# A change to a kernel

A Trainium2 kernel in raw Bass. Each change is traced through the code before it is run; then its result is given, and at the end why.

## The inputs

From the reference program:

~~~python
D_MODEL = 1024
BATCH = 1
SEQ = 256
DEPTH = 2
HEAD_DIM = 64
MIX_WIDTH = D_MODEL
N_HEADS_A = (MIX_WIDTH // 2) // (2 * HEAD_DIM)
DV_A = 2 * HEAD_DIM
N_HEADS_B = (MIX_WIDTH // 2) // HEAD_DIM
DILATED_PATTERNS = ((128, 1), (512, 4), (2048, 16))
N_HEADS_C = (MIX_WIDTH // 2) // HEAD_DIM
MOBA_BLOCK = 256
MOBA_TOPK = 3
MOBA_Q_CHUNK = 16
N_HEADS_D = (MIX_WIDTH // 2) // HEAD_DIM
FORGET_BIAS_INIT = 4.0
Q_BLOCK = 128
NUM_BUCKETS = 32
MAX_DISTANCE = 128
N_BIAS_HEADS = max(N_HEADS_A + N_HEADS_B, N_HEADS_C)
D_FF = -(-8 * D_MODEL // (3 * 256)) * 256
LN_EPS = 1e-5
DEEPNORM_ALPHA = (2 * DEPTH) ** 0.25
DEEPNORM_BETA = (8 * DEPTH) ** -0.25
ATTN_SCALE = HEAD_DIM ** -0.5
AB_SIZES = [N_HEADS_A * 2 * HEAD_DIM, N_HEADS_A * 2 * HEAD_DIM, N_HEADS_A * DV_A,
            N_HEADS_B * HEAD_DIM, N_HEADS_B * HEAD_DIM, N_HEADS_B * HEAD_DIM]
CD_SIZES = [N_HEADS_C * HEAD_DIM] * 3 + [N_HEADS_D * HEAD_DIM] * 3 + [N_HEADS_D]
IN_AB = sum(AB_SIZES)
NA_KH = 8
def setup_inputs(seed=0):
    out = dict(first_inputs(seed))
    for name, value in second_inputs(seed + 1).items():
        if name != "x":
            out[name + "_2"] = value
    return out
def setup_inputs(seed=0):
    import zlib
    import numpy as np
    out = dict(_drawn_inputs(seed))
    spreads = {}
    factors = {'b_ada': 3.955,
     'diff_subln_g': 8.0,
     'forget_b': 32.056,
     'b_ada_2': 2.797,
     'norm_g_2': 8.0,
     'qk_norm_g_2': 8.0,
     'na_rpb_2': 8.0,
     'wa_sink_2': 8.0}
    for name, (base, spread) in spreads.items():
        noise = np.random.default_rng([zlib.crc32(name.encode()), seed]).standard_normal(out[name].shape)
        drawn = base * np.exp(spread * noise) if base else spread * noise
        out[name] = jnp.asarray(drawn.astype(out[name].dtype))
    for name, factor in factors.items():
        out[name] = (out[name] * factor).astype(out[name].dtype)
    return out
~~~

## The kernel

This version passes the check below. Parts that the changes do not touch are left out, as marked.

~~~python
from contextlib import ExitStack
import numpy as np
import concourse.bass as bass
from concourse import mybir
F32 = mybir.dt.float32
F32R = mybir.dt.float32r
ALU = mybir.AluOpType
ACT = mybir.ActivationFunctionType
AX = mybir.AxisListType
P = 128
D = 1024
NT = D // P
T = 256
DFF = 2816
NF = DFF // P
DEPTH = 2
HD = 64
CW = 256
KC = 8
PIECE = 2
SPLIT = 4
RAW = 4
ALPHA = (2 * DEPTH) ** 0.25
LN_EPS, NORM_EPS = 1e-5, 1e-6
SCALE = HD ** -0.5
LAMBDA_INIT = 0.8 - 0.6
NA_H = 8
RPB_H, RPB_W = 15, 31
NEG = -1e30
BIAS_L = 384
AW = 512
AK = KC * CW // AW
AG = KC // AK
N_T5 = 20
NA_ROWS, NA_WIDTH = 7, 128
NA_LINE = 2 * NA_H * NA_ROWS * NA_WIDTH
# ... lines 37 to 83 left out
    def __init__(self, sem, credit=0):
        self.sem, self.total, self.credit = sem, credit, credit
    def take(self, n):
        at = self.total
        self.total += n
        return at
class At:
    def __init__(self, reg, u, unroll, n):
        self.reg, self.u, self.unroll, self.n = reg, u, unroll, n
    def __call__(self, f):
        first = f(self.u)
        if self.reg is None:
            return first
        steps = [f(self.u + self.unroll * k) for k in range(self.n)]
        by = steps[1] - steps[0]
        assert all(b - a == by for a, b in zip(steps, steps[1:])), steps
        return self.reg * by + first if by else first
def each(eng, lo, hi, unroll, body, chain=None, links=0):
    for s in range(lo, hi):
        body(At(None, s, 1, 1))
class Chain:
    def __init__(self, eng, sem):
        self.eng, self.sem, self.k, self.reg, self.per = eng, sem, 0, None, 0
    def enter(self, reg, per):
        self.reg, self.per, self.start = reg, per, self.k
    def leave(self, n):
        assert self.k - self.start == self.per, (self.k - self.start, self.per)
        self.k, self.reg = self.start + n * self.per, None
    def mark(self, ins):
        self.k += 1
        ins.then_inc(self.sem, 1)
        return self.k
    def wait(self, k):
        self.eng.wait_ge(self.sem, self.reg * self.per + k if self.reg is not None else k)
    def link(self, ins):
        self.wait(self.mark(ins))
class Chunk:
    def __init__(self, n, kind, weight, k0, kt, c0, cw, order):
        self.n, self.kind, self.weight = n, kind, weight
        self.k0, self.kt, self.c0, self.cw, self.order = k0, kt, c0, cw, order
        self.pieces = []
class Piece:
    def __init__(self, g, chunk, k0, kt):
        self.g, self.chunk, self.k0, self.kt = g, chunk, k0, kt
class Stage:
    def __init__(self, kind, *, ada=None, bias=None, bias_in=None, chunks=None, diff=None,
                 first=None, gain=None, gain_b=None, gate=None, groups=None, h_wait=None, half=None, hidden=None,
                 hi=None, host=None, items=None, koff=None, ktile=None, last_ln=None, layer=None, hosted=None,
                 mm=None, n=None, name=None, nblk=None, need=None, normed=None, o_wait=None, out=None, pairs=None,
                 q_in=None, qoff=None, qtile=None, ready=None, rmm=None, ro=None, root=None, rows=None, sums=None, scale=None,
                 shift=None, silu=None, sink=None, sq=None, steps=None, take=None, unroll=None, vblk=None,
# ... lines 135 to 139 left out
        self.last_ln, self.layer, self.hosted, self.mm, self.n = last_ln, layer, hosted, mm, n
        self.name, self.nblk, self.need, self.normed, self.o_wait, self.out = name, nblk, need, normed, o_wait, out
        self.pairs, self.q_in, self.qoff, self.qtile, self.ready = pairs, q_in, qoff, qtile, ready
        self.rmm, self.ro, self.root, self.rows, self.sums, self.scale = rmm, ro, root, rows, sums, scale
        self.shift, self.silu, self.sink, self.sq, self.steps = shift, silu, sink, sq, steps
        self.take, self.unroll, self.vblk, self.vcol, self.vrow = take, unroll, vblk, vcol, vrow
        self.vw, self.what, self.x, self.x_out, self.a32 = vw, what, x, x_out, a32
        self.halves, self.sub = halves, sub
class Group:
    def __init__(self, n, tally, done):
        self.n, self.tally, self.done = n, tally, done
class Item:
    def __init__(self, what, chunk, grp, host, n):
        self.what, self.chunk, self.grp, self.host, self.n = what, chunk, grp, host, n
class Rows:
    def __init__(self, chunks, host, grp):
        self.chunks, self.host, self.grp = chunks, host, grp
class Half:
    def __init__(self, n, p, qt, nb, q, k, qoff, koff, vblk, vcol, vw, vrow, bias, sink, diff, out):
        self.n, self.p, self.qt, self.nb, self.q, self.k = n, p, qt, nb, q, k
        self.qoff, self.koff, self.vblk, self.vcol, self.vw, self.vrow = qoff, koff, vblk, vcol, vw, vrow
        self.bias, self.sink, self.diff, self.out = bias, sink, diff, out
        self.units = 1 if diff else 2
        self.slots = 2 if nb == 4 else 1
class Step:
    def __init__(self, g, u, host, gg, ug):
        self.g, self.u, self.host, self.gg, self.ug = g, u, host, gg, ug
def build(nc, a, c, out):
    ctx = ExitStack()
    with ctx:
        _build(nc, ctx, a, c, out)
def _build(nc, ctx, a, c, out):
    def sem(name):
        return ctx.enter_context(nc.semaphore(name))
    def sb(name, shape, dt=F32):
        return ctx.enter_context(nc.sbuf_tensor(name, shape, dt))
    X = sb("X", [P, NT, 2 * T])
    HH = sb("H_hi", [P, NT, 2 * T], F32R)
    HL = sb("H_lo", [P, NT, 2 * T], F32R)
    RAWS = sb("raw_weights", [P, RAW, KC * CW])
    WH = sb("weight_hi", [P, SPLIT, PIECE * CW], F32R)
    WL = sb("weight_lo", [P, SPLIT, PIECE * CW], F32R)
    T1 = sb("tmp1", [P, 2, 2 * T])
    T2 = sb("tmp2", [P, 2, 2 * T])
    RB = sb("rstd", [P, 2 * T])
    ident = sb("ident", [P, P])
    ones = sb("ones", [P, P])
    head_cols = sb("head_cols", [P, 50])
    rotate = sb("rotate", [P, P])
    SILU_C = sb("silu_c", [P, 24])
    C_COLS = sb("c_cols", [P, 24])
    B1 = sb("b_ada_cols", [P, 2, 48])
    B2 = sb("b_ada2_cols", [P, 2, 72])
    G_COLS = sb("gain_cols", [P, 112])
    E_COLS = sb("head_gain_cols", [P, 9])
    AD = [sb("ada0", [P, 48, 1]), sb("ada1", [P, 48, 1]), sb("ada2", [P, 72, 2]), sb("ada3", [P, 72, 2])]
    GS = sb("gain_scale", [P, NT, 2])
    ACC = sb("ada_partial", [P, 2, 2, AW])
    EPS = sb("eps", [P, 2])
    SINK = sb("sink", [P, 16])
    LAM = sb("lam", [P, 8])
    FB = sb("forget_bias", [8, 1])
    NSINK = sb("neg_sink", [P, 16])
    MX = sb("max_part", [P, 4])
    MM = sb("max_all", [P, 4])
    NM = sb("neg_max", [P, 4])
    DS = sb("sink_less_max", [P, 4])
    RS = sb("row_sum", [P, 4])
    ES = sb("sink_exp", [P, 4])
    RI = sb("row_scale", [P, 4])
    base = (nc.sbuf_base + 63) // 64 * 64
    used = {"at": base}
    def region(name, shape, dt=F32, at=None):
        size = 4 * int(np.prod(shape[1:]))
        if at is None:
            at = used["at"]
            used["at"] = at + (size + 31) // 32 * 32
        return nc.alloc_sbuf_tensor_at(name, shape, dt, offset=at)
    AH = region("hidden_hi", [P, NF, 2 * T], F32R)
    AL = region("hidden_lo", [P, NF, 2 * T], F32R)
    used["at"] = base
    QB = region("q", [P, 8, 2 * T])
    KB = region("k", [P, 8, 2 * T])
    VB = region("v", [P, 4 * 640])
    PR = region("probs", [P, 4, 512])
    PT = region("probs_turned", [P, 4, 4, P])
    BT = region("bias", [P, 4096])
    o_at = used["at"]
    OF = region("o_diff", [P, 4, T])
    COS = region("cos", [P, T], at=o_at)
    SIN = region("sin", [P, T], at=o_at + 4 * T)
    dup = [region(f"dup{k}", [P, P], at=o_at + 8 * T + 4 * P * k) for k in range(2)]
    CAUSAL = region("causal", [P, T])
    NEIGH = region("neighbour", [P, T])
    WINDOW = region("window", [P, 2, T])
    assert used["at"] <= nc.sbuf_usable_end and base + 2 * NF * 2 * T * 4 <= nc.sbuf_usable_end
    used["at"] = base
    XIN = region("x_rows", [P, 2, D])
    CIN = region("ctx_rows", [P, 2, D])
    ROWS = [region(f"rows{k}", [n, P]) for k, n in enumerate((120, 72, 72, 112, 9))]
    ONEHOT = region("onehot", [32, BIAS_L])
    TABLE = region("table", [32, N_T5])
    T5MASK = region("t5_mask", [N_T5, BIAS_L])
    T5ROW = region("t5_rows", [N_T5, BIAS_L])
    RPB = region("rpb_rows", [NA_H, 2, NA_ROWS, NA_WIDTH])
    LROW = region("lambda_rows", [P, 4, HD])
    LPROD = region("lambda_prod", [P, 2, HD])
    assert used["at"] <= nc.sbuf_usable_end
    OUTR = XIN
    HEAD_ROWS = PR[0:26, :, :].rearrange("p j n -> p (j n)")
    FD = PR[0:8, 0, 0:T]
    FD_ABS = PR[0:8, 0, T:2 * T]
    FD_MIN = PR[0:8, 1, 0:T]
    FD_ONE = PT[0:8, 0, 0:2, :]
    CUM = BT[0:8, 8 * T:9 * T]
    NCUM = BT[0:8, 9 * T:10 * T]
    NEGSEL = BT[0:8, 10 * T:10 * T + 8 * P].rearrange("h (a p) -> h a p", a=8)
    BANK = [ctx.enter_context(nc.psum_tensor(f"bank{b}", [P, 512], F32)) for b in range(8)]
    PAIR = [(BANK[0], BANK[1]), (BANK[2], BANK[3])]
    B_T, B_STAT, B_ADA = (BANK[4], BANK[5]), BANK[6], BANK[7]
    B_O = (BANK[6], BANK[7])
    t5_dram = nc.dram_tensor("t5_skew", (T5_COPIES, N_T5, BIAS_L), F32, kind="Internal").ap()
    na_lines = nc.dram_tensor("na_lines", (2 * NA_H, NA_ROWS * NA_WIDTH), F32, kind="Internal").ap()
    na_dram = nc.dram_tensor("na_skew", (64, NA_LINE), F32, kind="Internal").ap()
# ... lines 264 to 272 left out
    TURN_BANKS = (3, 4, 5, 6, 1, 0, 3, 4)
# ... lines 274 to 296 left out
    sub_sq, sub_mm, sub_rt = sem("sub_sq"), sem("sub_mm"), sem("sub_root")
# ... lines 298 to 301 left out
    CHUNKS, PIECES, GROUPS, ADA = [], [], [], []
    W = {"ada": [a["w_ada"][0], a["w_ada"][1], a["w_ada_2"][0], a["w_ada_2"][1]]}
    counts = {"a": 0, "f": 0}
    def view(w):
        return w.rearrange("(t p) n -> p t n", p=P)
    def chunk(kind, w, k0, kt, c0, cw=CW, order=None):
        ch = Chunk(len(CHUNKS), kind, w, k0, kt, c0, cw, order)
        CHUNKS.append(ch)
        if kind == "g":
            for k in range(0, kt, PIECE):
                pc = Piece(len(PIECES), ch, k, min(PIECE, kt - k))
                PIECES.append(pc)
                ch.pieces.append(pc)
        else:
            ch.raw_order = counts[kind]
            counts[kind] += 1
        return ch
    def group(engine):
        tally = ev_act if engine == "act" else ev_dve
        g = Group(n=len(GROUPS), tally=tally, done=tally.take(1) + 1)
        GROUPS.append(g)
        return g
    ada_at = {"m": 0, "c": 0}
    ADA_CHUNKS = [24, 24, 36, 36]
    def ada_chunk():
        m, k = ada_at["m"], ada_at["c"]
        ch = chunk("a", view(W["ada"][m]), AK * (k % AG), AK, AW * (k // AG), AW, order=(m, k // AG))
        ADA.append(ch)
        ada_at["c"] += 1
        if ada_at["c"] == ADA_CHUNKS[m]:
            ada_at.update(m=m + 1, c=0)
        return ch
    PLAN = []
    state = {"q_in": 0, "normed": None, "hosted": 0}
    def add(kind, **k):
        now = dict(h_wait=h_ready.total, o_wait=o_done.total, x=x_ready.total,
                   bias_in=bias_in.total, last_ln=False)
        PLAN.append(Stage(kind, **{**now, **k}))
        return PLAN[-1]
    def ada_run(n):
        add("ada", chunks=[ada_chunk() for _ in range(n)], hosted=len(ADA))
    def need(ada, last):
        n = sum(ADA_CHUNKS[:ada]) + D // CW * (last + 1)
        assert n <= len(ADA), (n, len(ADA))
        return n // AG
    def mod(kind, ada, shift, scale, n, gain=None, gain_b=None, last_ln=False):
        s = add(kind, ada=ada, shift=shift, scale=scale, n=n, gain=gain, gain_b=gain_b, last_ln=last_ln,
                need=None if last_ln else need(ada, max(shift, scale)))
        if kind != "mod":
            s.x = x_ready.total
            s.stat_in, s.stat = stat_in.take(8), stat_mm.take(8)
            s.rstd = rstd_sq.take(1)
            if kind == "ln":
                s.mean, s.cen = mean_mm.take(1), centred.take(8)
        if kind == "ln":
            s.x_out = x_ready.take(1)
        if not last_ln:
            s.src = mod_src.take(8) if kind != "mod" else None
            s.hi, s.t2, s.h = (t.take(8) for t in (mod_hi, mod_t2, h_ready))
    def ffn(w_in, w_out, n, ada, gate, half, hosted, first):
        steps, host = [], hosted
        for s in range(NF // 2):
            g = chunk("g", view(w_in), 0, KC, CW * s)
# ... lines 365 to 368 left out
            ready=act_ready.take(11), host=host)
        groups = []
        for m in range(4):
            cs = [chunk("g", view(w_out), k, min(KC, NF - k), CW * m) for k in range(0, NF, KC)]
            groups.append(Rows(chunks=cs, host=ada_chunk() if host and m < 3 else None,
                               grp=group("dve")))
        add("proj", n=n, groups=groups, ada=ada, gate=gate, half=half, hidden=True, first=first,
            ready=act_ready.total, x_out=x_ready.take(1),
            need=need(ada, gate))
    def w_out(w, n, ada, gate, first, hosted):
        groups = [Rows(chunks=[chunk("g", view(w), 0, KC, CW * m)], host=ada_chunk() if m < hosted else None,
                       grp=group("dve")) for m in range(4)]
        add("proj", n=n, groups=groups, ada=ada, gate=gate, half=False, hidden=False, first=first,
            ready=o_done.total, x_out=x_ready.take(1),
            need=need(ada, gate))
    def qkv(w, items, n, hosted, q_n, layer):
        st = add("qkv", n=n, items=[], ready=h_ready.total, first=n == T, layer=layer)
        for c0, what in items:
            if what[0] == "forget":
                st.items.append(Item(what=what, chunk=chunk("f", view(w), 0, KC, c0, 8), grp=None, host=None, n=n))
            else:
                ch = chunk("g", view(w), 0, KC, c0)
                host = ada_chunk() if len(st.items) < hosted else None
                st.items.append(Item(what=what, chunk=ch, grp=group("act"), host=host,
                                     n=q_n if what[0] == "q" else n))
        st.done = ev_act.total
        st.hosted = len(ADA)
        state.update(q_in=st.done, normed=None, hosted=st.hosted)
    def heads(qtile, ktile, vcol, out, bias, sink=None, diff=False, nblk=lambda qt: 4, qoff=0, koff=0, vblk=0,
              vrow=640, vw=P):
        return [Half(n=0, p=p, qt=qt, nb=nblk(qt), q=qtile(p), k=ktile(p), qoff=qoff, koff=koff, vblk=vblk,
                     vcol=vcol(p), vw=vw, vrow=vrow, bias=bias and (lambda hh, p=p, qt=qt: bias(p, hh, qt)),
                     sink=None if sink is None else sink(p), diff=diff, out=out(p))
                for p in range(4) for qt in range(2)]
    def attention(halves, sub=None):
        s = add("attn", halves=halves, sub=sub, **state)
        s.bias_in = bias_in.total
        for n, h in enumerate(halves):
            h.n = n
            h.u, h.ex = scores.take(2), exp_done.take(2)
            h.mx, h.sc = nmax.take(1), scaled.take(1)
            h.sk = sink_done.take(1) if h.sink is not None else None
            h.pb = probs.take(h.units)
            h.second = second.take(1) if h.diff else None
            h.pv = pv_done.take(1)
            h.o = o_done.take(1) if h.qt else o_done.total
        for n, h in enumerate(halves):
            h.tu, h.cp = turned.take(h.slots), copied.take(h.slots)
            if sub and n == sub[1]:
                s.sub_cp = copied.take(2)
        at = 0
        for h in halves:
            h.pt = at
            at += h.slots
    def causal_heads(q, k, vcol, out_tile, bias, diff=False):
        return heads(lambda p: q + p, lambda p: k + p, lambda p: vcol + P * p, lambda p: out_tile + p, bias,
                     diff=diff, nblk=lambda qt: qt + 1, vrow=D)
    def t5(h0):
        def bias(p, hh, qt):
            at = T * h0(p, hh) + (P if qt == 0 else 0)
            return BT[:, at:at + P * (qt + 1)]
        return bias
# ... lines 431 to 437 left out
    add("bias", what="t5", rows=(0, 12), take=bias_in.take(16 * 9))
    attention(causal_heads(0, 0, 0, 0, t5(lambda p, hh: p), diff=True)
              + causal_heads(4, 4, 512, 4, t5(lambda p, hh: 4 + 2 * p + hh)), sub=(10, 11, 12))
    w_out(a["w_o"][0], T, 0, 2, True, 4)
    mod("ln", 0, 3, 4, T, gain=0, gain_b=32)
    ffn(a["w_ffn_in"][0], a["w_ffn_out"][0], T, 0, 5, False, True, True)
    mod("ln", 1, 0, 1, T, gain=8, gain_b=40)
    qkv(a["w_in_cd"][0],
# ... lines 446 to 451 left out
    FORGET = PLAN[-1].halves[8:]
    w_out(a["w_o"][1], T, 1, 2, True, 3)
    mod("ln", 1, 3, 4, T, gain=16, gain_b=48)
    ffn(a["w_ffn_in"][1], a["w_ffn_out"][1], T, 1, 5, False, True, True)
    mod("ln", 1, 0, 0, T, gain=24, gain_b=56, last_ln=True)
    for l in range(DEPTH):
        last = l == DEPTH - 1
        n = 2 * T
        mod("rms", 2 + l, 0, 1, n, gain=64 + 24 * l)
        ffn(a["w_ffn_up_2"][l, 0], a["w_ffn_down_2"][l, 0], n, 2 + l, 2, True, True, False)
        mod("rms", 2 + l, 3, 4, n, gain=64 + 24 * l + 8)
        qkv(a["w_in_2"][l],
            [(0, ("q", 0)), (256, ("q", 2)), (512, ("q", 4)), (768, ("q", 6)), (1024, ("k", 0)),
             (1280, ("k", 2)), (1536, ("v", 0)), (1792, ("v", 256)), (2048, ("kv",))], n, 8, T if last else n, 2 + l)
        add("bias", what="na", layer=l, take=bias_in.take(16 * 39))
        tiles = [(i, 2 * T) for i in (12, 8, 9, 10, 11)] + [(i, T if last else n) for i in (4, 5, 6, 7, 0, 1, 2, 3)]
        add("qk_norm", layer=l, items=tiles, sq=qn_sq.take(13), sums=qn_sums.take(13), mm=qn_mm.take(13),
            root=qn_root.take(1), out=qn_out.take(13), rmm=rope_mm.take(7), ro=rope_out.take(7),
            q_in=state["q_in"], bias_in=bias_in.total)
        state["normed"] = (qn_out.total, rope_out.total)
        halves = heads(lambda p: p, lambda p: p, lambda p: P * p, lambda p: p,
                       lambda p, hh, qt: BT[:, 512 * (2 * p + hh) + T * qt:512 * (2 * p + hh) + T * qt + T])
        halves += heads(lambda p: 4 + p, lambda p: 5 + p // 2, lambda p: 512 + HD * (p // 2), lambda p: 4 + p,
                        lambda p, hh, qt: WINDOW[:, qt, :], sink=lambda p: 8 * l + 2 * p, vw=HD)
        if not last:
            one = dict(nblk=lambda qt: 2, qoff=T, koff=T, vblk=2, bias=None)
            halves += heads(lambda p: p, lambda p: p, lambda p: P * p, lambda p: p, **one)
# ... lines 479 to 483 left out
        mod("rms", 2 + l, 6, 7, n2, gain=64 + 24 * l + 16)
        ffn(a["w_ffn_up_2"][l, 1], a["w_ffn_down_2"][l, 1], n2, 2 + l, 8, True, not last, False)
    add("finish")
    assert len(ADA) == sum(ADA_CHUNKS), len(ADA)
    def raw_ap(n, kt, cw):
        return RAWS[:, n % RAW, 0:kt * cw].rearrange("p (t n) -> p t n", t=kt)
    def wait_landed(eng, at, f):
        eng.wait_ge(landed[f(at.u).n % RAW], at(lambda s: 16 * (f(s).n // RAW + 1)))
    def wait_split(eng, at, f):
        eng.wait_ge(lo_done[f(at.u).g % 2], at(lambda s: f(s).g // 2 + 1))
    def split_low(eng, at, f):
        p = f(at.u)
        ch = p.chunk
        eng.wait_ge(hi_done, at(lambda s: f(s).g + 1))
        eng.tensor_tensor(WL[:, p.g % SPLIT, 0:p.kt * CW].rearrange("p (t n) -> p t n", n=CW),
                          raw_ap(ch.n, ch.kt, CW)[:, p.k0:p.k0 + p.kt, :],
                          WH[:, p.g % SPLIT, 0:p.kt * CW].rearrange("p (t n) -> p t n", n=CW).bitcast(F32),
                          ALU.subtract).then_inc(lo_done[p.g % 2], 1)
    def ahead(at, f, split, late):
        p = f(at.u)
        if p.g + SPLIT >= len(PIECES):
            return
        if PIECES[p.g + SPLIT].chunk.n - p.chunk.n > RAW:
            late.append(p.g + SPLIT)
        else:
            split(at, lambda s: PIECES[f(s).g + SPLIT])
    def wait_slot(eng, at, f):
        if f(at.u).n < RAW:
            return
        before = lambda s: CHUNKS[f(s).n - RAW]
        if before(at.u).kind == "g":
            wait_split(eng, at, lambda s: before(s).pieces[-2])
            if at.reg is not None:
                eng.sem_inc(sp_waited, 1)
            wait_split(eng, at, lambda s: before(s).pieces[-1])
        else:
            eng.wait_ge(ada_used if before(at.u).kind == "a" else forget_used,
                        at(lambda s: before(s).raw_order + 1))
        if at.reg is not None:
            eng.sem_inc(sp_waited, 1)
    def unroll(s):
        return 4 if s.host else 2
    act_waited, pool_waited, sp_waited = sem("act_waited"), sem("pool_waited"), sem("sp_waited")
    def wait_apart(eng, on, value, count):
        eng.wait_ge(on, value)
        eng.sem_inc(count, 1)
# ... lines 530 to 532 left out
        def load(at, f):
            ch = f(at.u)
            wait_slot(sp, at, f)
            src = ch.weight[:, ch.k0:ch.k0 + ch.kt, bass.ds(at(lambda s: f(s).c0), ch.cw)]
            sp.dma_start(raw_ap(ch.n, ch.kt, ch.cw), src).then_inc(landed[ch.n % RAW], 16)
        def load_one(ch):
            load(At(None, 0, 1, 1), lambda s: ch)
        def ffn_in(s):
            def step(at):
                load(at, lambda k: s.steps[k].g)
                if s.host:
                    load(at, lambda k: s.steps[k].host)
                load(at, lambda k: s.steps[k].u)
            step(At(None, 0, 1, 1))
            step(At(None, 1, 1, 1))
            each(sp, 2, 10, unroll(s), step)
            step(At(None, 10, 1, 1))
# ... lines 550 to 577 left out
        for s, after in zip(PLAN, PLAN[1:] + [None]):
# ... lines 579 to 602 left out
        def const(dst, src):
            pool.dma_start(dst, src).then_inc(const_in, 16)
# ... lines 605 to 628 left out
        def low(s):
            def tile(at):
                par = at.u % 2
                t = at(lambda k: k)
                pool.wait_ge(mod_hi.sem, at(lambda k: s.hi + k + 1))
                pool.wait_ge(mod_t2.sem, at(lambda k: s.t2 + k + 1))
                pool.tensor_tensor(HL[:, bass.ds(t, 1), 0:s.n], T2[:, par:par + 1, 0:s.n],
                                   HH[:, bass.ds(t, 1), 0:s.n].bitcast(F32), ALU.subtract
                                   ).then_inc(h_ready.sem, 1)
            each(pool, 0, 8, 2, tile)
        def ffn_in(s):
            def step(at):
                t = at(lambda k: 2 * k)
                pool.wait_ge(act_hi.sem, at(lambda k: s.hi + k + 1))
                pool.tensor_tensor(AL[:, bass.ds(t, 2), 0:s.n], T2[:, :, 0:s.n],
                                   AH[:, bass.ds(t, 2), 0:s.n].bitcast(F32), ALU.subtract
                                   ).then_inc(act_ready.sem, 1)
            each(pool, 0, 10, unroll(s), step)
            step(At(None, 10, 1, 1))
# ... lines 648 to 662 left out
    def _(pe):
        closed, one = {"at": 0}, At(None, 0, 1, 1)
        def mm(o, w, x, start, stop):
            return pe.matmul(o, w, x, start=start, stop=stop, skip_group_check=True)
        def product(o, kt, wh, wl, xh, xl, start, stop):
            mm(o, wh, xh, start, False)
            mm(o, wh, xl, False, False)
            return mm(o, wl, xh, False, stop)
        def ada(at, f):
            close(f(at.u).raw_order)
        def close(a):
            while closed["at"] < a // AG:
                sum_rows(closed["at"])
                closed["at"] += 1
        def sum_rows(g):
            nv = 1 if ADA[AG * g].order[0] < 2 else 2
            pe.wait_ge(ada_used, AG * (g + 1))
            if g > 0:
                pe.wait_ge(ada_out, g)
            for j in range(AW // P):
                for v in range(nv):
                    ins = mm(B_ADA[:, j * nv + v:j * nv + v + 1],
                             ACC[:, g % 2, v, j * P:(j + 1) * P], ones[:, 0:1], True, True)
            ins.then_inc(ada_sum, 1)
        def wait_bank(at, f):
            g = f(at.u)
            if g.n >= 2:
                before = lambda s: GROUPS[f(s).n - 2]
                pe.wait_ge(before(at.u).tally.sem, at(lambda s: before(s).done))
        def features(at, f, grp, kt_all, k_base, xh, xl, n, width=2, left=None, ready=None):
            ch = f(at.u)
# ... lines 694 to 708 left out
        def tokens(ch, grp, n, col, cw, bank_of, at_col):
            def part(wh, wl, k, kk):
                for tt in range(n // P):
                    o = bank_of(tt)[:, at_col(tt):at_col(tt) + cw]
                    first = kk == 0 and at_col(tt) == 0
                    h, lo = HH[:, kk, tt * P:(tt + 1) * P], HL[:, kk, tt * P:(tt + 1) * P]
                    mm(o, h, wh[:, k, col:col + cw], first, False)
                    mm(o, h, wl[:, k, col:col + cw], False, False)
                    ins = mm(o, lo, wh[:, k, col:col + cw], False, kk == KC - 1)
                return ins
            return part
        def modulated(last):
            return lambda kk: pe.wait_ge(h_ready.sem, last - NT + kk + 1)
        def qkv(s):
            for it in s.items:
                ch, grp = it.chunk, it.grp
                ready = modulated(s.ready) if it is s.items[0] else None
                if it.what[0] == "forget":
                    wait_landed(pe, one, lambda _: ch)
                    w = raw_ap(ch.n, KC, 8)
                    for k in range(KC):
                        mm(B_STAT[0:8, 0:T], w[:, k, :], HH[:, k, 0:T].bitcast(F32), k == 0, False)
                        ins = mm(B_STAT[0:8, 0:T], w[:, k, :], HL[:, k, 0:T].bitcast(F32), False, k == KC - 1)
                    ins.then_inc(forget_used, 1)
                    continue
# ... lines 734 to 743 left out
                if it.host:
                    ada(one, lambda _: it.host)
            if s.hosted:
                close(s.hosted)
        def ffn_in(s):
            def step(at, ready=None):
                wait_bank(at, lambda k: s.steps[k].gg)
                features(at, lambda k: s.steps[k].g, s.steps[at.u].gg, KC, 0, HH, HL, s.n, ready=ready)
                if s.host:
                    ada(at, lambda k: s.steps[k].host)
                wait_bank(at, lambda k: s.steps[k].ug)
                features(at, lambda k: s.steps[k].u, s.steps[at.u].ug, KC, 0, HH, HL, s.n)
            step(At(None, 0, 1, 1), modulated(s.h_wait))
            each(pe, 1, 11, unroll(s), step)
        def proj(s, norm):
            xh, xl, kt = (AH, AL, NF) if s.hidden else (HH, HL, NT)
            if not s.hidden:
                pe.wait_ge(o_done.sem, s.ready)
            def hidden(kk):
                if kk % 2 == 0:
                    pe.wait_ge(act_ready.sem, s.ready - NF // 2 + kk // 2 + 1)
            def two(at):
                for b in range(2):
                    grp = lambda k: s.groups[2 * k + b]
                    wait_bank(at, lambda k: grp(k).grp)
                    for j in range(len(grp(0).chunks)):
                        features(at, lambda k: grp(k).chunks[j], grp(at.u).grp, kt, KC * j, xh, xl, s.n,
                                 ready=hidden if s.hidden and at.u == 0 and b == 0 else None)
                    if grp(at.u).host:
                        ada(at, lambda k: grp(k).host)
                    if b or at.u:
                        sums(norm, 2 * at.u + b - 1, s.groups[2 * at.u + b - 1].grp.done)
            for k in range(2):
                two(At(None, k, 1, 1))
        def setup():
            pe.wait_ge(rows_in, 16 * 14)
            at = 0
            for r in ROWS:
                n = r.shape[0]
                ins = pe.transpose(BANK[0][:, at:at + n], r[:, :], ident[0:n, 0:n])
                at += n
            ins.then_inc(setup_mm, 1)
            pe.wait_ge(const_in, 16 * 9)
            mm(BANK[2][0:N_T5, 0:BIAS_L], TABLE[:, :], ONEHOT[:, :], True, True).then_inc(setup_mm, 1)
            pe.wait_ge(tokens_in, 32)
            for i, b in enumerate(TURN_BANKS):
# ... lines 790 to 792 left out
                for t in range(2):
                    for q in range(2):
                        ins = pe.transpose(BANK[b][:, T * t + P * q:T * t + P * q + P],
                                           src[:, q, P * (2 * k + t):P * (2 * k + t + 1)], ident[:, :])
                ins.then_inc(setup_mm, 1)
        def sums(s, m, done=None):
            for t in (2 * m, 2 * m + 1):
                if s.kind == "ln":
                    if done:
                        pe.wait_ge(ev_dve.sem, done)
                    ins = mm(B_STAT[:, 0:s.n], ones[:, :], X[:, t, 0:s.n], t == 0, t == NT - 1)
                    if t == NT - 1:
                        ins.then_inc(mean_mm.sem, 1)
                elif s.kind == "rms":
                    squares(s, t, B_STAT)
        def squares(s, t, bank):
            pe.wait_ge(stat_in.sem, s.stat_in + t + 1)
            mm(bank[:, 0:s.n], ones[:, :], T1[:, t % 2, 0:s.n], t == 0, t == NT - 1).then_inc(stat_mm.sem, 1)
        def stats(s, before):
            pe.wait_ge(x_ready.sem, s.x)
            for m in range(3 if before.kind == "proj" else 0, 4):
                sums(s, m)
            if s.kind == "ln":
                for t in range(NT):
                    squares(s, t, B_T[0])
        def qk_norm(s):
            for i, (t, w) in enumerate(s.items):
                pe.wait_ge(qn_sq.sem, s.sq + i + 1)
                mm(B_STAT[0:26, 0:w], head_cols[:, 24 - 2 * t:50 - 2 * t], T1[:, i % 2, 0:w], i == 0, i == 12
                   ).then_inc(qn_sums.sem, 1)
            pe.wait_ge(bias_in.sem, s.bias_in)
            pe.wait_ge(qn_rstd, s.layer + 1)
            for i, (t, w) in enumerate(s.items):
                if i >= 2:
                    pe.wait_ge(qn_out.sem, s.out + i - 1)
                mm(B_T[i % 2][:, 0:w], HEAD_ROWS[:, P * t:P * t + P], RB[0:26, 0:w], True, True).then_inc(qn_mm.sem, 1)
            for r in range(5):
                pe.wait_ge(qn_out.sem, s.out + (1, 6, 7, 8, 9)[r])
                if r >= 2:
                    pe.wait_ge(rope_out.sem, s.ro + r - 1)
                src = QB[:, 3 + r, 0:T] if r else KB[:, 4, 0:T]
                mm(BANK[2 + r % 2][:, 0:T], rotate[:, :], src, True, True).then_inc(rope_mm.sem, 1)
            pe.wait_ge(rope_out.sem, s.ro + 1)
            for kv in range(2):
                mm(BANK[kv][:, :], dup[kv][:, :], KB[:, 4, :], True, True).then_inc(rope_mm.sem, 1)
        def attn(s):
            def score(h):
                nk, at = P * h.nb, h.qoff + P * h.qt
                forget = h in FORGET
                if h is FORGET[0]:
                    pe.wait_ge(fg_cum, 2)
                    pe.wait_ge(fg_sel, 16)
                pe.wait_ge(exp_done.sem, h.ex - 2)
                for hh in range(2):
                    half = slice(HD * hh, HD * hh + HD)
                    o = BANK[2 * (h.n % 2) + hh]
                    ins = mm(o[:, 0:nk], QB[half, h.q, at:at + P], KB[half, h.k, h.koff:h.koff + nk], True,
                             not forget)
                    if forget:
                        sel = NEGSEL[:, 2 * h.p + hh, :]
                        mm(o[:, 0:nk], sel, CUM[:, 0:nk], False, False)
                        for b in range(h.nb):
                            ins = mm(o[:, P * b:P * b + P], NCUM[:, P * h.qt:P * h.qt + P], sel, False, b == h.nb - 1)
                    ins.then_inc(scores.sem, 1)
            def turn(h):
                for k in range(h.slots):
                    bank = B_T[h.cp % 2 if k == 0 else (h.cp + 1) % 2]
                    pe.wait_ge(copied.sem, h.cp + k - 1)
                    col = 0
                    for hh in range(h.units) if h.slots == 1 else (k,):
                        pe.wait_ge(probs.sem, h.pb + hh + 1)
                        for b in range(h.nb):
                            ins = pe.transpose(bank[:, col:col + P], PR[:, 2 * (h.n % 2) + hh, P * b:P * b + P],
                                               ident[:, :])
                            col += P
                    ins.then_inc(turned.sem, 1)
            def values(h, pair):
                vb = VB[:, 0:4 * 640 if h.vrow == 640 else 2 * h.vrow].rearrange("p (b n) -> p b n", n=h.vrow)
                pe.wait_ge(copied.sem, h.cp + h.slots)
                if h.qt == 0:
                    pe.wait_ge(o_done.sem, h.o - 1)
                o = B_O[pair % 2][:, P * h.qt:P * h.qt + P]
                for b in range(h.nb):
                    for hh in range(h.units):
                        pt = PT[:, (h.pt + hh) % 4, b, :] if h.slots == 2 else PT[:, h.pt % 4, hh * h.nb + b, :]
                        vc = h.vcol + (HD * hh if h.vw == P and not h.diff else 0)
                        w = P if h.diff else HD
                        ins = mm(o if h.diff else o[HD * hh:HD * hh + HD, :], vb[:, h.vblk + b, vc:vc + w], pt,
                                 b == 0, b == h.nb - 1)
                ins.then_inc(pv_done.sem, 1)
            def sub_sums():
                for j in range(2):
                    pe.wait_ge(sub_sq, j + 1)
                    pe.wait_ge(copied.sem, s.sub_cp + j - 1)
                    mm(B_T[(s.sub_cp + j) % 2][:, :], ones[:, :], T1[:, j, :], True, True).then_inc(sub_mm, 1)
            pe.wait_ge(ev_act.sem, s.q_in)
            if s.normed:
                pe.wait_ge(qn_out.sem, s.normed[0])
                pe.wait_ge(rope_out.sem, s.normed[1])
            pe.wait_ge(ada_out, s.hosted // AG)
            hs = s.halves
            score(hs[0])
            score(hs[1])
            for i, h in enumerate(hs):
                if i + 2 < len(hs):
                    score(hs[i + 2])
                turn(h)
                if i:
                    values(hs[i - 1], (i - 1) // 2)
                if s.sub and i == s.sub[1]:
                    sub_sums()
            values(hs[-1], (len(hs) - 1) // 2)
        def finish(s):
            pe.wait_ge(x_ready.sem, s.x)
            for b in range(4):
                q, f0 = b // 2, 4 * (b % 2)
                for t in range(4):
                    ins = pe.transpose(BANK[b][:, P * t:P * t + P], X[:, f0 + t, P * q:P * q + P], ident[:, :])
                ins.then_inc(out_mm, 1)
        for before, s, after in zip([None] + PLAN, PLAN, PLAN[1:] + [None]):
            if s.kind == "setup":
                setup()
            elif s.kind == "ada":
                for ch in s.chunks:
                    ada(one, lambda _, ch=ch: ch)
                close(s.hosted)
            elif s.kind in ("ln", "rms"):
                stats(s, before)
            elif s.kind == "qkv":
                qkv(s)
            elif s.kind == "ffn_in":
                ffn_in(s)
            elif s.kind == "proj":
                proj(s, after)
# ... lines 927 to 933 left out
    def _(act):
# ... lines 935 to 937 left out
        def split(at, f):
            p = f(at.u)
            ch = p.chunk
            wait_landed(act, at, lambda s: f(s).chunk)
            act.wait_ge(piece_used.sem, at(lambda s: f(s).g + 1))
            act.activation(WH[:, p.g % SPLIT, 0:p.kt * CW].rearrange("p (t n) -> p t n", n=CW),
                           raw_ap(ch.n, ch.kt, CW)[:, p.k0:p.k0 + p.kt, :], ACT.Copy).then_inc(hi_done, 1)
        def flush():
            while late:
                g = late.pop(0)
                split(one, lambda _: PIECES[g])
        def used(at, f):
            act.wait_ge(piece_used.sem, at(lambda s: f(s).g + SPLIT + 1))
        def rows(dst, src):
            act.dma_start(dst, src).then_inc(rows_in, 16)
        def setup():
# ... lines 954 to 956 left out
            rows(ROWS[0][24:120, :], a["b_ada"].rearrange("l (t p) -> (l t) p", p=P))
            rows(ident[:, :], c["ident"])
            rows(ones[:, :], c["ones"])
            for l in range(2):
                rows(ROWS[1 + l][:, :], a["b_ada_2"][l].rearrange("(t p) -> t p", p=P))
# ... lines 962 to 982 left out
        def square(s, t):
            act.wait_ge(stat_mm.sem, s.stat + t - 1)
            act.activation(T1[:, t % 2, 0:s.n], X[:, t, 0:s.n], ACT.Square).then_inc(stat_in.sem, 1)
        def squares(s, m, done):
            if s.kind == "rms":
                act.wait_ge(ev_dve.sem, done)
                for t in (2 * m, 2 * m + 1):
                    square(s, t)
        def stats(s, before):
            act.wait_ge(x_ready.sem, s.x)
            for t in range(6 if s.kind == "rms" and before.kind == "proj" else 0, NT):
                if s.kind == "ln":
                    act.wait_ge(centred.sem, s.cen + t + 1)
                square(s, t)
            act.wait_ge(stat_mm.sem, s.stat + NT)
            bank, eps = (B_T[0], EPS[:, 0:1]) if s.kind == "ln" else (B_STAT, EPS[:, 1:2])
            act.activation(RB[:, 0:s.n], bank[:, 0:s.n], ACT.Sqrt, bias=eps, scale=1.0 / D).then_inc(rstd_sq.sem, 1)
        def modulate(s):
# ... lines 1001 to 1016 left out
        def qkv(s):
            if s.layer == 0:
                act.wait_ge(skew_out, 48)
            for it in s.items:
# ... lines 1021 to 1046 left out
            def hidden_hi(at):
                t = at(lambda k: 2 * k)
                wait_apart(act, act32.sem, at(lambda k: s.a32 + k + 1), act_waited)
                act.activation(AH[:, bass.ds(t, 2), 0:n], T2[:, :, 0:n], ACT.Copy).then_inc(act_hi.sem, 1)
# ... lines 1051 to 1065 left out
        def proj(s, norm):
            for m, g in enumerate(s.groups):
                for ch in g.chunks:
                    for p in ch.pieces:
                        ahead(one, lambda _: p, split, late)
                    if m and ch is g.chunks[0]:
                        squares(norm, m - 1, s.groups[m - 1].grp.done)
        def forget_logs():
            act.wait_ge(forget_used, 1)
            act.activation(FD, B_STAT[0:8, 0:T], ACT.Identity, bias=FB[:, 0:1]).then_inc(fg_x, 1)
            act.wait_ge(fg_abs, 1)
            chain.link(act.activation(FD_ABS, FD_ABS, ACT.Exp, scale=-1.0))
            act.activation(FD_ABS, FD_ABS, ACT.Ln, bias=1.0).then_inc(fg_exp, 1)
        def qk_norm(s):
            act.wait_ge(ev_act.sem, s.q_in)
            for i, (t, w) in enumerate(s.items):
                if i >= 2:
                    act.wait_ge(qn_sums.sem, s.sums + i - 1)
                src = QB[:, t, 0:w] if t < 8 else KB[:, t - 8, 0:w]
                act.activation(T1[:, i % 2, 0:w], src, ACT.Square).then_inc(qn_sq.sem, 1)
            act.wait_ge(qn_sums.sem, s.sums + 13)
            act.activation(RB[0:26, :], B_STAT[0:26, :], ACT.Sqrt, bias=EPS[0:26, 1:2], scale=1.0 / HD
                           ).then_inc(qn_root.sem, 1)
        def attn(s):
            hs = s.halves
            def exp(h):
                first = 2 * (h.n % 2)
                act.wait_ge(nmax.sem, h.mx + 1)
                if h.n >= 2:
                    before = hs[h.n - 2]
                    act.wait_ge(turned.sem, before.tu + before.slots)
                if h.sink is not None:
                    act.activation(ES[:, first:first + 2], DS[:, first:first + 2], ACT.Exp).then_inc(sink_done.sem, 1)
                for hh in range(2):
                    j, nk = first + hh, P * h.nb
                    act.activation(PR[:, j, 0:nk], BANK[j][:, 0:nk], ACT.Exp, bias=NM[:, j:j + 1],
                                   accum_out=RS[:, j:j + 1]).then_inc(exp_done.sem, 1)
            def copy(h):
                for k in range(h.slots):
                    nb = h.nb if h.slots == 2 else h.units * h.nb
                    slot = h.pt + k
                    act.wait_ge(turned.sem, h.tu + k + 1)
                    if slot >= 4:
                        reader = [g for g in hs if g.pt <= slot - 4 < g.pt + g.slots][0]
                        act.wait_ge(pv_done.sem, reader.pv + 1)
                    bank = B_T[(h.cp + k) % 2]
                    act.activation(PT[:, slot % 4, 0:nb, :], bank[:, 0:P * nb].rearrange("p (b n) -> p b n", n=P),
                                   ACT.Copy).then_inc(copied.sem, 1)
            def sub_squares():
                for j in range(2):
                    act.wait_ge(o_done.sem, hs[4 * j + 3].o + 1)
                    act.activation(T1[:, j, :].rearrange("p (t n) -> p t n", t=2), OF[:, 2 * j:2 * j + 2, :], ACT.Square
                                   ).then_inc(sub_sq, 1)
            def sub_roots():
                for j in range(2):
                    act.wait_ge(sub_mm, j + 1)
                    ins = act.activation(T2[:, j, :], B_T[(s.sub_cp + j) % 2][:, :], ACT.Sqrt, bias=EPS[:, 0:1],
                                         scale=1.0 / P)
                    ins.then_inc(copied.sem, 1)
                act.wait_ge(copied.sem, s.sub_cp + 2)
                act.sem_inc(sub_rt, 1)
            exp(hs[0])
            for i, h in enumerate(hs):
                if i + 1 < len(hs):
                    exp(hs[i + 1])
                copy(h)
                if s.sub and i == s.sub[0]:
                    sub_squares()
                if s.sub and i == s.sub[1]:
                    sub_roots()
        for before, s, after in zip([None] + PLAN, PLAN, PLAN[1:] + [None]):
# ... lines 1137 to 1160 left out
    def _(dve):
# ... lines 1162 to 1165 left out
        def split(at, f):
            split_low(dve, at, f)
        def flush():
            while late:
                g = late.pop(0)
                split(one, lambda _: PIECES[g])
        def used(at, f):
            dve.wait_ge(piece_used.sem, at(lambda s: f(s).g + SPLIT + 1))
# ... lines 1174 to 1197 left out
        def ahead_of(at, f, host=None):
            n = len(f(at.u).pieces)
            for i in range(n):
                ahead(at, lambda k: f(k).pieces[i], split, late)
                if host:
                    ada(at, host, i, n)
        def close(a):
            while closed["read"] < a // AG:
                columns(closed["read"])
                closed["read"] += 1
        def columns(g):
            m, at = ADA[AG * g].order
            nv, n = 1 if m < 2 else 2, AW // P
            bias = (B1 if m < 2 else B2)[:, m % 2, :]
            dve.wait_ge(ada_sum, g + 1)
            b = bias[:, n * at:n * at + n]
            if nv == 2:
                b = b[:, :, None].broadcast_to([P, n, 2])
                o, i = AD[m][:, n * at:n * at + n, :], B_ADA[:, 0:2 * n].rearrange("p (c v) -> p c v", v=2)
            else:
                o, i = AD[m][:, n * at:n * at + n, 0], B_ADA[:, 0:n]
            dve.tensor_tensor(o, i, b, ALU.add).then_inc(ada_out, 1)
# ... lines 1220 to 1242 left out
        def lambdas():
            dve.wait_ge(setup_mm, 2)
            dve.tensor_tensor(T5ROW[:, :], BANK[2][0:N_T5, 0:BIAS_L], T5MASK[:, :], ALU.add).then_inc(t5_rows, 1)
            pairs = LROW[:, :, :].rearrange("p (a b) d -> p a b d", b=2)
            chain.link(dve.tensor_tensor(LPROD[:, :, :], pairs[:, :, 0, :], pairs[:, :, 1, :], ALU.mult))
            dve.tensor_reduce(LAM[:, 0:2], LPROD[:, :, :], AX.X, ALU.add).then_inc(lam_sum, 1)
            dve.wait_ge(lam_exp, 1)
            ins = dve.scalar_tensor_tensor(out=LAM[:, 4:5], in0=LAM[:, 3:4], scalar=LAMBDA_INIT, in1=LAM[:, 2:3],
                                           op0=ALU.subtract, op1=ALU.subtract)
            chain.link(ins)
            dve.sem_inc(region_free, 1)
            dve.wait_ge(setup_act, 8)
        def flat(ap):
            return ap.rearrange("p o n -> p (o n)")
# ... lines 1257 to 1302 left out
            def step(at):
                ahead_of(at, lambda k: s.steps[k].g, (lambda k: s.steps[k].host) if s.host else None)
                ahead_of(at, lambda k: s.steps[k].u)
                used(at, lambda k: s.steps[k].u.pieces[-1])
                dve.wait_ge(silu_g.sem, at(lambda k: s.silu + k + 1))
                dve.wait_ge(act_ready.sem, at(lambda k: s.ready + k))
                pair = PAIR[s.steps[at.u].ug.n % 2]
                for j in range(2):
                    ins = dve.tensor_tensor(T2[:, j, 0:n], T1[:, j, 0:n], pair[j][:, 0:n], ALU.mult)
                ins.then_inc(act32.sem, 1)
                dve.wait_ge(act32.sem, at(lambda k: s.a32 + k + 1))
                dve.sem_inc(ev_dve.sem, 1)
# ... lines 1315 to 1349 left out
        def sub_norm():
            dve.wait_ge(sub_rt, 1)
            for j in range(2):
                o, r = OF[:, 2 * j:2 * j + 2, :], T2[:, j, :].rearrange("p (t n) -> p t n", t=2)
                chain.link(dve.reciprocal(r, r))
                chain.link(dve.scalar_tensor_tensor(out=o, in0=o, scalar=E_COLS[:, 0:1], in1=r, op0=ALU.mult,
                                                    op1=ALU.mult))
                chain.link(dve.tensor_copy(HH[:, 2 * j:2 * j + 2, 0:T], o))
                chain.link(dve.tensor_tensor(HL[:, 2 * j:2 * j + 2, 0:T], o,
                                             HH[:, 2 * j:2 * j + 2, 0:T].bitcast(F32), ALU.subtract))
# ... lines 1360 to 1372 left out
        def qk_norm(s):
# ... lines 1374 to 1378 left out
            for i, (t, w) in enumerate(s.items):
                x = QB[:, t, 0:w] if t < 8 else KB[:, t - 8, 0:w]
                k = 1 + 4 * s.layer + (0 if t < 4 else 2 if t < 8 else 1 if t < 12 else 3)
                dve.wait_ge(qn_mm.sem, s.mm + i + 1)
                dve.scalar_tensor_tensor(out=x, in0=x, scalar=E_COLS[:, k:k + 1], in1=B_T[i % 2][:, 0:w],
                                         op0=ALU.mult, op1=ALU.mult).then_inc(qn_out.sem, 1)
# ... lines 1385 to 1451 left out
            def join(h):
                first, nk = 2 * (h.n % 2), P * h.nb
                dve.wait_ge(second.sem, h.second + 1)
                dve.scalar_tensor_tensor(out=PR[:, first, 0:nk], in0=PR[:, first, 0:nk], scalar=RI[:, first:first + 1],
                                         in1=PR[:, first + 1, 0:nk], op0=ALU.mult, op1=ALU.add).then_inc(probs.sem, 1)
            def take(h, pair):
                o = B_O[pair % 2][:, 0:T]
                dve.wait_ge(pv_done.sem, h.pv + 1)
                if h.diff:
                    dve.tensor_copy(OF[:, h.out, :], o).then_inc(o_done.sem, 1)
                else:
                    hi, lo = HH[:, h.out, h.qoff:h.qoff + T], HL[:, h.out, h.qoff:h.qoff + T]
                    chain.link(dve.tensor_copy(hi, o))
                    dve.tensor_tensor(lo, o, hi.bitcast(F32), ALU.subtract).then_inc(o_done.sem, 1)
# ... lines 1466 to 1512 left out
_INS = ["x", "c", "rel_bias", "w_ada", "b_ada", "ln_g", "ln_b", "w_in_ab", "diff_lambda", "diff_subln_g",
        "w_in_cd", "forget_b", "w_o", "w_ffn_in", "w_ffn_out", "c_2", "ctx_2", "c_ctx_2", "w_ada_2", "b_ada_2",
        "norm_g_2", "w_ffn_up_2", "w_ffn_down_2", "w_in_2", "w_out_2", "qk_norm_g_2", "na_rpb_2", "wa_sink_2"]
def kernel(**inputs):
# ... lines 1517 to 1520 left out
    for name in _INS:
        v = np.ascontiguousarray(inputs[name])
        arrays[f"in_{name}_dram"] = v
        a[name] = nc.dram_tensor(f"in_{name}_dram", v.shape, mybir.dt.from_np(v.dtype), kind="ExternalInput").ap()
    for name, v in shape_constants().items():
        v = np.ascontiguousarray(v, dtype=np.float32)
        arrays[f"const_{name}_dram"] = v
        c[name] = nc.dram_tensor(f"const_{name}_dram", v.shape, F32, kind="ExternalInput").ap()
    out = nc.dram_tensor("out_0_dram", (1, T, D), F32, kind="ExternalOutput").ap()
# ... lines 1530 to 1533 left out
~~~

## The check

Each version is built for the chip and then run in the instruction-level simulator with its race detector on. The run must end, and the outputs must be finite and agree with the reference within bounds. A version can fail by a data race, a semaphore race, a deadlock, NaN or inf, wrong values, a read of memory that it has not written, or a refusal by the build. The simulator fills memory that was never written with NaN and refuses most reads of bytes that still belong to an earlier tile.

## Change 1, to the kernel above

~~~diff
--- before.py
+++ after.py
@@ -332,7 +332,7 @@
             ada_at.update(m=m + 1, c=0)
         return ch
     PLAN = []
-    state = {"q_in": 0, "normed": None, "hosted": 0}
+    state = {"q_in": 0, "normed": None, "hosted": 0, "layer": 0}
     def add(kind, **k):
         now = dict(h_wait=h_ready.total, o_wait=o_done.total, x=x_ready.total,
                    bias_in=bias_in.total, last_ln=False)
@@ -393,7 +393,7 @@
                                      n=q_n if what[0] == "q" else n))
         st.done = ev_act.total
         st.hosted = len(ADA)
-        state.update(q_in=st.done, normed=None, hosted=st.hosted)
+        state.update(q_in=st.done, normed=None, hosted=st.hosted, layer=layer)
     def heads(qtile, ktile, vcol, out, bias, sink=None, diff=False, nblk=lambda qt: 4, qoff=0, koff=0, vblk=0,
               vrow=640, vw=P):
         return [Half(n=0, p=p, qt=qt, nb=nblk(qt), q=qtile(p), k=ktile(p), qoff=qoff, koff=koff, vblk=vblk,
@@ -836,6 +836,10 @@
             for kv in range(2):
                 mm(BANK[kv][:, :], dup[kv][:, :], KB[:, 4, :], True, True).then_inc(rope_mm.sem, 1)
         def attn(s):
+            def busy(h, n):
+                after_sub = s.sub and h.n == s.sub[1] + 1
+                for _ in range(n if h.nb < 4 and h.vrow == D and not after_sub else 0):
+                    mm(B_T[h.cp % 2][:, 0:P], ident[:, :], ones[:, :], True, True)
             def score(h):
                 nk, at = P * h.nb, h.qoff + P * h.qt
                 forget = h in FORGET
@@ -894,8 +898,10 @@
             score(hs[0])
             score(hs[1])
             for i, h in enumerate(hs):
+                busy(h, 5)
                 if i + 2 < len(hs):
                     score(hs[i + 2])
+                busy(h, 5)
                 turn(h)
                 if i:
                     values(hs[i - 1], (i - 1) // 2)
~~~

### Trace

1. Hunks in order.
 - `state` gains `"layer": 0`.
 - `qkv` also stores `layer=layer` in `state`; `attention` passes it on through `**state`.
 - `attn` on the PE gains `busy(h, n)`: n matmuls of `ident` by `ones` into `B_T[h.cp % 2][:, 0:P]` (bank 4 or 5, columns 0–127), with no wait and no increment.
 - The loop calls `busy(h, 5)` twice per half, before `score(hs[i + 2])` and before `turn(h)`.

2. Is `layer` a legal Stage keyword, and does it disturb anything? `Stage.__init__` lists `layer=None` and sets `self.layer`. `add("attn", halves=halves, sub=sub, **state)` has no other `layer`. The printed attn code does not read it. Closed.

3. Are the operands legal? `ident` and `ones` are [128,128] fp32 in SBUF, filled during setup, and setup's transposes read `ident` after `rows_in`. The output is 128 fp32 columns within one bank. `start=True` clears `has_written` over the bank. Transposes that follow overwrite, and PE matmuls complete in program order and here all span 128 rows, so PE-to-PE overlap is harmless. No accumulation is open in `B_T` inside the loop, apart from single-matmul `sub_sums`.

4. Which halves run it? `h.nb < 4 and h.vrow == D`. `causal_heads` gives `vrow=D` and nb 1 or 2, so all 16 halves of the first attention qualify. The later heads with vrow 640 are excluded. With `sub=(10, 11, 12)`, `after_sub` removes only `h.n == 12`. The second attention's head list is left out.

5. The bank's reader is ACT: `copy` reads `B_T[(h.cp + k) % 2]`, and `sub_roots` reads `B_T[(s.sub_cp + j) % 2]`. The guard in the original is `turn`'s `pe.wait_ge(copied.sem, h.cp + k - 1)`, meaning that copy number cp−2, the last reader of the same bank, is done. `busy` stands before that wait. Does something earlier on the PE give the same count?

6. Offsets from the stage's first copy number: h0..h11 have cp 0..11; `s.sub_cp = copied.take(2)` takes 12 and 13; h12 has 14, h13 15, h14 16, h15 17.
 - Trips 0 and 1: no earlier reader within the stage; before a later stage, the previous one ended on `values(hs[-1])`, which waits for its last copy.
 - Trip 5: `busy(h5)` needs copied ≥ 4. Trip 4 ended with `values(h3)`, which waits `h.cp + h.slots` = 4. Equal, so the bank is free.
 - Trip 11: needs 10; `values(h9)` in trip 10 waited for 10. Equal again.

7. Trip 12 is skipped by `after_sub`. Trip 13: `busy(h13)` writes `B_T[15 % 2]`, the bank that sub root number 13 reads (same parity), and so needs copied ≥ 14. Trip 12 ran `score(h14)`, waiting for the exps of h12; `turn(h12)`, waiting copied ≥ 13; and `values(h11)`, waiting copied ≥ 12. h11 has `qt == 1`, so `o_done` is not waited on. The count stops at 13: only root 0 is known finished.

8. Can another wait carry the order? On ACT, trip 11 issues `exp(h12)`, `copy(h11)`, then both roots. Exp of h12 precedes the roots and proves nothing about root 1. Exp of h13 follows `act.wait_ge(copied.sem, s.sub_cp + 2)`, but the PE waits for it only in `score(h15)`, after the first `busy(h13, 5)`. Hence the second call is ordered and the first is not.

9. `turn(h12)` also waits for `probs` of h12. These come from DVE after exp of h12; `sub_norm`, which waits `sub_rt`, would lend the missing order only if it ran before them. The DVE loop is left out; no printed line places it so.

10. Trip 14 needs 15; `values(h12)` in trip 13 waits 14 + 1 = 15. Trip 15 needs 16; `values(h13)` waits 16. Only trip 13 is short by one.

11. The collision: root 1 is a 512-column Sqrt read on ACT; after root 0 signals 13, the PE needs only two transposes and `values(h11)` before writing columns 0–127 of that bank. The Trainium skill's page on PSUM says that two engines on one bank and quadrant at once raise `PSUM_COLLISION`, and that readers get wrong data.

12. Forecast: the run should be stopped by a data race between `busy(h13, 5)` before `score(h15)` and the second `sub_roots` activation. Wrong values in `T2` would be its consequence and rank behind it. No wait is added that could deadlock, and no operand is refused. The remaining doubt is the unseen DVE order.

Verdict before the run: it fails with a data race (chance of passing: 17 in 100).

### Result

The version failed with a data race.

~~~text
PsumBankConflict: PSUM bank conflict (core 0): PE WRITE(bank5) and the earlier Activation READ(bank5) both use PSUM bank 5, partitions 0-31, and nothing orders them: the earlier instruction is Activation instruction #150 and engine PE is only synchronized with Activation instructions through #149.
Prior Instruction I-18722 : ACT Activation wait:S[sub_mm]>=2 out=[dt.float32@tmp2_set+512:[[1024, 128], [1, 512]]] in=[dt.float32@bank5_set:[[512, 128], [1, 512]], dt.float32@eps_set:[[2, 128], [1, 1]], 0.0078125, 0] func=ActivationFunctionType.Sqrt  update:S[turned_copied]++1
Current Instruction I-2641 :  PE Matmult out=[dt.float32@bank5_set:[[512, 128], [1, 128]]] in=[dt.float32@ones_set:[[128, 128], [1, 128]], dt.float32@ident_set:[[128, 128], [1, 128]]] start_tensor_calc=True stop_tensor_calc=True tile_size=(128, 128) tile_position=(0, 0) 
~~~

## Trying a fix

Steps 7 and 8 found this fault: Activation #150, waiting for sub_mm 2, is root 1 reading bank5; PE, synchronized through #149, knows only root 0. The first `busy(h13, 5)` needs copied 14, so `busy` must take `turn`'s wait, which keeps every matmul.

~~~diff
--- before.py
+++ after.py
@@ -839,6 +839,8 @@
             def busy(h, n):
                 after_sub = s.sub and h.n == s.sub[1] + 1
-                for _ in range(n if h.nb < 4 and h.vrow == D and not after_sub else 0):
-                    mm(B_T[h.cp % 2][:, 0:P], ident[:, :], ones[:, :], True, True)
+                if h.nb < 4 and h.vrow == D and not after_sub:
+                    pe.wait_ge(copied.sem, h.cp - 1)
+                    for _ in range(n):
+                        mm(B_T[h.cp % 2][:, 0:P], ident[:, :], ones[:, :], True, True)
             def score(h):
                 nk, at = P * h.nb, h.qoff + P * h.qt
~~~

For h13 the wait is for 14, the increment of root 1 itself, so the write to bank5 follows that read. Root 1 needs only `sub_mm` 2, issued in trip 11, so no deadlock arises. The copy of h12 may increment early, but ACT orders it after both roots. Elsewhere the count repeats what `values` already waited for. The left-out heads of the second attention are the remaining risk, and a small one. Chance of passing: 90 in 100.

The patched version passed the check.

The pass confirms that the first `busy(h13, 5)` lacked only `turn`'s wait; the patched version was not run on a chip. This is a cure: no matmul is dropped, but that call no longer overlaps root 1. "Elsewhere the count repeats what `values` already waited for" fails in trips 0 and 1 of the first attention, where no `values` has run; the waits there, for -1 and 0 when counted from the stage's first copy number as in step 6, hold trivially.

## Why change 1 failed

The deciding rule is on the Trainium skill's PSUM page: a TensorE write and a ScalarE read must not meet in one bank and quadrant. Before the change, the first write to a turned bank came in `turn`, after `pe.wait_ge(copied.sem, h.cp + k - 1)`, which covers the bank's last reader, a root included. On a chip an overlap raises `PSUM_COLLISION` and mostly spoils the read; not run.

The trace in hindsight. The forecast was right, and steps 7 and 8 decided it. The recount of trips 5, 11, 14 and 15 (4, 10, 15, 16) agrees. Step 6 is incomplete on "before a later stage": between the attentions the two `ln` stages also have ACT read `B_T[0]`, reads the PE is likely ordered after through the `h_ready` waits in `qkv`. Step 6 also passes over what came before the first attention: setup's transposes fill banks 4 and 5 (`TURN_BANKS`), and the readers of those banks are on left-out lines. Step 9 rested on the left-out DVE loop, and the failing run settles that doubt: DVE lent no order. The left-out head list of the second attention, step 4, stays unseen; the patched version passed with it.

To carry over. When unguarded writes to a rotating PSUM bank are placed ahead of the bank's own wait, recount for every trip which reader the previous waits cover, above all after an insertion such as `copied.take(2)`, which puts a new last reader on each of the two banks and so concerns two following items, not one.
